# A change to a kernel

A Trainium2 kernel in Tile. Each change is traced through the code before it is run; then its result is given, and at the end why.

## The inputs

From the reference program:

~~~python
D_MODEL = 1024
BATCH = 1
SEQ = 256
DEPTH = 2
GRID_W = 64
CTX_LEN = 256
HEAD_DIM = 64
ATTN_WIDTH = D_MODEL // 2
N_Q_HEADS = ATTN_WIDTH // HEAD_DIM
N_KV_HEADS = N_Q_HEADS // 4
GQA_GROUP = N_Q_HEADS // N_KV_HEADS
KV_WIDTH = N_KV_HEADS * HEAD_DIM
POOL_WINDOWS = (2, 4, 8, 16)
N_POOL_GROUPS = len(POOL_WINDOWS)
POOL_WIDTH = D_MODEL // 4
POOL_GROUP = POOL_WIDTH // N_POOL_GROUPS
N_FOURIER_GROUPS = 4
FOURIER_WIDTH = D_MODEL // 4
FOURIER_GROUP = FOURIER_WIDTH // N_FOURIER_GROUPS
MIX_WIDTH = ATTN_WIDTH + POOL_WIDTH + FOURIER_WIDTH
Q_END = ATTN_WIDTH
K_END = Q_END + KV_WIDTH
KV_END = K_END + KV_WIDTH
POOL_END = KV_END + POOL_WIDTH
IN_WIDTH = POOL_END + FOURIER_WIDTH
D_FF = -(-8 * D_MODEL // (3 * 256)) * 256
Q_BLOCK = 128
ROPE_THETA = 10000.0
EPS = 1e-6
CONV_WIDTH = 512
CONV_K = 31
N_HEADS = 8
QK_DIM = 64
V_DIM = 2 * QK_DIM
ATTN_WIDTH_2 = N_HEADS * V_DIM
QK_COLS = N_HEADS * 2 * QK_DIM
D_FF_2 = 4 * D_MODEL
ROPE_BASE = 10000.0
CONV_OFF = 0
def setup_inputs(seed=0):
    out = dict(first_inputs(seed))
    for name, value in second_inputs(seed + 1).items():
        if name != "x":
            out[name + "_2"] = value
    return out
def setup_inputs(seed=0):
    import zlib
    import numpy as np
    out = dict(_drawn_inputs(seed))
    spreads = {}
    factors = {'b_ada': 2.813,
     'g_mix': 5.12,
     'g_ffn': 3.017,
     'q_gain': 8.0,
     'k_gain': 8.0,
     'pool_scale': 7.207,
     'norm1_g_2': 8.0,
     'b_gate_2': 64.0,
     'q_norm_g_2': 28.929,
     'k_norm_g_2': 25.067,
     'lam_q_2': 3.752,
     'lam_k_2': 3.771,
     'attn_norm_g_2': 64.0,
     'b_dw_2': 64.0,
     'conv_ln_g_2': 64.0,
     'conv_ln_b_2': 64.0,
     'norm2_g_2': 6.733}
    for name, (base, spread) in spreads.items():
        noise = np.random.default_rng([zlib.crc32(name.encode()), seed]).standard_normal(out[name].shape)
        drawn = base * np.exp(spread * noise) if base else spread * noise
        out[name] = __import__('jax').numpy.asarray(drawn.astype(out[name].dtype))
    for name, factor in factors.items():
        out[name] = (out[name] * factor).astype(out[name].dtype)
    return out
~~~

## The kernel

This version passes the check below. Parts that the changes do not touch are left out, as marked.

~~~python
import math
from contextlib import ExitStack
import numpy as np
import concourse.bass as bass
import concourse.tile as tile
from concourse import mybir
from concourse.masks import make_identity
from concourse._compat import with_exitstack
F32 = mybir.dt.float32
F32R = mybir.dt.float32r
AF = mybir.ActivationFunctionType
ALU = mybir.AluOpType
AX = mybir.AxisListType
PSUM = bass.MemoryType.PSUM
P = 128
D = 1024
# ... lines 17 to 24 stand in the diff
        pool = lambda name, bufs, **k: ctx.enter_context(tc.tile_pool(name=name, bufs=bufs, **k))
        self.cp = pool("cp", 1)
        self.raw = pool("raw", 2)
        self.whp = pool("whp", 4)
        self.wlp = pool("wlp", 4)
# ... lines 30 to 37 stand in the diff
            "ti": (pool("ti", 8), 16),
            "th": (pool("th", 8), 16),
            "ta": (pool("ta", 24), 16),
        }
        self.psum = {n: pool("ps" + n, b, space=PSUM) for n, b in
                     (("mm", 3), ("S", 2), ("T", 1), ("po", 1), ("ms", 1))}
# ... lines 44 to 49 stand in the diff
    def sb(self, tag, w=None, dt=F32):
        pool, n = self.pools[tag]
        t = pool.tile([P, n], dt, tag=tag, name=self.nm(tag))
        return t if w is None else t[:, :w]
    def act(self, w=None, dt=F32):
        return self.sb("act", w, dt)
    def ps(self, tag):
        return self.psum[tag].tile([P, 512], F32, tag=tag, name=self.nm("p" + tag))
    def const(self, shape, s, dt=F32):
        return self.cp.tile(shape, dt, tag=s, name=s)
    def layer(self, shape, s, **k):
        return self.lay.tile(shape, F32, tag=s, name=self.nm(s), **k)
    def soon(self):
        return self.tc.high_priority(100000)
    def wunits(self, src):
        nc = self.nc
        kk = src.shape[0] // P
        with self.soon():
            raw = self.raw.tile([P, 2048], F32, tag="raw", name=self.nm("raw"))
            rv = raw[:, : kk * 256].rearrange("p (k n) -> p k n", n=256)
            nc.sync.dma_start(rv, src.rearrange("(k p) n -> p k n", p=P))
        hi, lo = [], []
        k = 0
        while k < kk:
            m = min(4, kk - k)
            with self.soon():
                h = self.whp.tile([P, 1024], F32R, tag="wh", name=self.nm("wh"))
                l = self.wlp.tile([P, 1024], F32R, tag="wl", name=self.nm("wl"))
                r = raw[:, k * 256 : (k + m) * 256]
                nc.scalar.copy(h[:, : m * 256], r)
                nc.vector.tensor_tensor(l[:, : m * 256], r, h[:, : m * 256].bitcast(F32), op=ALU.subtract)
            for i in range(m):
                hi.append(h[:, i * 256 : (i + 1) * 256])
                lo.append(l[:, i * 256 : (i + 1) * 256])
# ... lines 84 to 90 stand in the diff
        n = len(hi)
# ... lines 92 to 107 stand in the diff
        nc = self.nc
        hi, lo = self.wunits(src)
        xh, xl = xs
        n = len(hi)
        for pr in pairs:
            bank = self.ps("mm")
            for jj in range(2):
                o = bank[:, jj * 256 : jj * 256 + 256]
                t = slice((2 * pr + jj) * P, (2 * pr + jj + 1) * P)
                for k in range(n):
                    nc.tensor.matmul(o, lhsT=xh[k][:, t], rhs=hi[k], start=(k == 0), stop=False)
                    nc.tensor.matmul(o, lhsT=xh[k][:, t], rhs=lo[k], start=False, stop=False)
                    nc.tensor.matmul(o, lhsT=xl[k][:, t], rhs=hi[k], start=False, stop=(k == n - 1))
            evac(pr, bank)
    def split(self, hi, lo, src):
        self.nc.scalar.copy(hi, src)
        self.nc.vector.tensor_tensor(lo, src, hi.bitcast(F32), op=ALU.subtract)
    def split_act(self, src, dst, ch, nT):
        x, l = self.act(dt=F32R), self.act(dt=F32R)
        self.split(x, l, src)
        for b in range(len(ch)):
            dst[0].append(x[:, b * nT : (b + 1) * nT])
            dst[1].append(l[:, b * nT : (b + 1) * nT])
    def rpow(self, ss, w, inv, tag):
        m = self.sb(tag, w)
        self.nc.vector.tensor_scalar(m, ss, inv, EPS, op0=ALU.mult, op1=ALU.add)
        r = self.sb(tag, w)
        self.nc.gpsimd.tensor_tensor(r, m, self.mhalf[:, :w], op=ALU.pow)
        return r
    def setup(self):
        nc = self.nc
        self.ident = self.const([P, P], "ident")
        make_identity(nc, self.ident)
# ... lines 141 to 147 left out
        self.cv = {}
    def cond(self, sfx):
        nc, a = self.nc, self.a
        stg = self.sb("tmp")
        nc.gpsimd.dma_start(stg[0:8, 0:P], a["c" + sfx].rearrange("b (k p) -> (b k) p", p=P))
        nc.gpsimd.dma_start(stg[8:16, 0:P], a["c_ctx" + sfx].rearrange("(k p) -> k p", p=P))
        ps = self.ps("ms")
# ... lines 155 to 158 left out
        nc.scalar.activation(t, c, AF.Tanh, scale=0.5)
        u = self.sb("ti")
        nc.vector.scalar_tensor_tensor(u, t, 1.0, c, op0=ALU.add, op1=ALU.mult)
        cv = self.layer([P, KC, 32], "cv", bufs=1)
        nc.gpsimd.memset(cv, 0.0)
        nc.vector.tensor_scalar(cv[:, :, 0:2], u.rearrange("p (s k) -> p k s", s=2), 0.5, None, op0=ALU.mult)
        self.cv[sfx] = cv
    def columns(self, name, parts):
        nc = self.nc
        stg = self.sb("tmp")
        n = 0
        for ap in parts:
            nc.gpsimd.dma_start(stg[n : n + ap.shape[0], 0:P], ap)
            n += ap.shape[0]
        ps = self.ps("ms")
        nc.tensor.transpose(ps[:, :n], stg[:n, :P], self.ident[:n, :n])
# ... lines 175 to 179 left out
    def ada_begin(self, sfx, i, bcol, g1, g2, h1, h2):
        A = self.layer([P, 48, 2], "ada")
        w = self.a["w_ada" + sfx][i]
        for u in (0, 4, 1, 5, 2, 6, 3, 7) + tuple(range(8, 24)):
            v = u // 4
            post = {1: ("sc", g1), 4: ("sc", g2), 2: ("ga", h1), 5: ("ga", h2)}.get(v)
            self.queue.append((A, u, w, sfx, bcol, post))
        return A
    def ada_step(self):
        nc = self.nc
        A, u, w, sfx, bcol, post = self.queue.pop(0)
        with self.soon():
            raw = self.raw.tile([P, 2048], F32, tag="raw", name=self.nm("raw"))
            rv = raw.rearrange("p (k n) -> p k n", n=256)
            nc.sync.dma_start(rv, w[:, u * 256 : (u + 1) * 256].rearrange("(k p) n -> p k n", p=P))
        ps = self.ps("ms")
        for i in range(2):
            for j in range(4):
                k = 2 * j + i
                nc.tensor.matmul(ps[32 * j : 32 * j + 32, :256], lhsT=self.cv[sfx][:, k, :], rhs=rv[:, k, :],
                                 start=(i == 0), stop=(i == 1))
        s = self.sb("po")
        nc.vector.tensor_copy(s, ps[:, :256])
        for t in range(2):
            nc.tensor.transpose(ps[:, 256 + t * P : 256 + (t + 1) * P], s[:, t * P : (t + 1) * P], self.ident)
        r = self.sb("ti", 4).rearrange("p (t s) -> p t s", s=2)
        nc.vector.tensor_reduce(r, ps[:, 256:].rearrange("p (t j q) -> p t q j", t=2, j=4)[:, :, 0:2, :],
                                axis=AX.X, op=ALU.add)
        o = A[:, 2 * u : 2 * u + 2, :]
        nc.vector.tensor_tensor(o, r, bcol[:, 2 * u : 2 * u + 2].unsqueeze(2).to_broadcast([P, 2, 2]), op=ALU.add)
        if post is None:
            return
        kind, v = post
        if kind == "sc":
            c = (2 * u) % 8
            nc.vector.scalar_tensor_tensor(o, o, 1.0, v[:, c : c + 2].unsqueeze(2).to_broadcast([P, 2, 2]),
                                           op0=ALU.add, op1=ALU.mult)
        elif v != 1.0:
            nc.vector.tensor_scalar(o, o, v, None, op0=ALU.mult)
    def tick(self, n=1):
        while n and self.queue:
            self.ada_step()
            n -= 1
    def need(self, A, units):
        while self.queue and any(q[0] is A and q[1] < units for q in self.queue):
            self.ada_step()
    def load_tokens(self, src, c0):
        nc = self.nc
        raw = self.raw.tile([P, 2048], F32, tag="raw", name=self.nm("xr"))
        nc.sync.dma_start(raw.rearrange("p (t d) -> p t d", t=2), src.rearrange("(t p) d -> p t d", p=P))
        for k in range(0, KC, 2):
            ps = self.ps("S")
            for kk in range(2):
                for t in range(2):
                    o = (kk * 2 + t) * P
                    nc.tensor.transpose(ps[:, o : o + P], raw[:, t * D + (k + kk) * P :][:, :P], self.ident)
            for kk in range(2):
                eng = nc.vector.tensor_copy if k % 4 else nc.scalar.copy
                eng(self.xT[k + kk][:, c0 : c0 + T], ps[:, kk * 256 : (kk + 1) * 256])
    def rstd_bcast(self, sq, nt, inv):
        nc = self.nc
        ss = self.ps("S")
        for j in range(nt):
            nc.tensor.matmul(ss[:, j : j + 1], lhsT=sq[:, j * P : (j + 1) * P], rhs=self.ones[:, 0:1],
                             start=True, stop=True)
        r = self.rpow(ss[:, :nt], nt, inv, "ti")
        R = self.ps("T")[:, : nt * P]
        for j in range(nt):
            nc.tensor.matmul(R[:, j * P : (j + 1) * P], lhsT=r[:, j : j + 1].to_broadcast([P, P]), rhs=self.ident,
                             start=True, stop=True)
        return R
    def sumsq(self, tiles, n):
        nc = self.nc
        acc = None
        for k, t in enumerate(tiles):
            sq = self.sb("tmp", n)
            nc.scalar.activation(sq, t[:, :n], AF.Square)
            if acc is None:
                acc = sq
            else:
                nc.vector.tensor_tensor(acc, acc, sq, op=ALU.add)
        return acc
    def norm(self, n, A, scb, shb):
        nc = self.nc
        R = self.rstd_bcast(self.sumsq(self.xT, n), n // P, 1.0 / D)
        hh, hl = [], []
        per = 512 // n
        for k in range(KC):
            if k % per == 0:
                h, l = self.act(dt=F32R), self.act(dt=F32R)
            t = self.sb("tmp", n)
            nc.vector.tensor_tensor(t, self.xT[k][:, :n], R, op=ALU.mult)
            for s in range(n // T):
                c = slice(s * T, (s + 1) * T)
                nc.scalar.activation(t[:, c], t[:, c], AF.Identity, bias=A[:, shb + k, s : s + 1],
                                     scale=A[:, scb + k, s : s + 1])
# ... lines 276 to 280 left out
    def residual(self, k0, ch, ps, A, gb, nT):
        for b, m in enumerate(ch):
            k = k0 + m
            for s in range(nT // T):
                c = slice(s * T, (s + 1) * T)
                self.nc.vector.scalar_tensor_tensor(self.xT[k][:, c], ps[:, b * nT + s * T : b * nT + (s + 1) * T],
                                                    A[:, gb + k, s : s + 1], self.xT[k][:, c],
                                                    op0=ALU.mult, op1=ALU.add)
# ... lines 289 to 302 left out
    def heads(self, ps, n, pr, tab, dup=1):
        nc = self.nc
        G, cs, sn, inner = tab
        w = 2 * n * 64
        out = self.sb("zo")
        z = self.sb("hd", w)
        t3 = lambda x: x.rearrange("p (t c) -> p t c", t=2)
        h3 = lambda x: x.rearrange("p (h d) -> p h d", d=64)
        h4 = lambda x: x.rearrange("p (t h d) -> p t h d", t=2, d=64)
        nc.scalar.copy(t3(z), ps)
        sq = self.sb("hd", w)
        nc.scalar.activation(sq, z, AF.Square)
        ss = self.sb("th", 2 * n)
        nc.vector.tensor_reduce(ss, h3(sq), axis=AX.X, op=ALU.add)
        r = self.rpow(ss, 2 * n, 1.0 / 64, "th")
        y = self.sb("hd", w)
        if pr == 0:
            nc.gpsimd.tensor_tensor(h4(y), h4(z), cs.unsqueeze(2).to_broadcast([P, 2, n, 64]), op=ALU.mult)
            for s in range(2):
                for o in range(32 // inner):
                    a = o * 2 * inner + s * inner
                    b = o * 2 * inner + (1 - s) * inner
                    nc.vector.tensor_tensor(h4(sq)[:, :, :, a : a + inner], h4(z)[:, :, :, b : b + inner],
                                            sn[:, :, a : a + inner].unsqueeze(2).to_broadcast([P, 2, n, inner]),
                                            op=ALU.mult)
            nc.vector.tensor_tensor(y, y, sq, op=ALU.add)
        else:
            nc.gpsimd.tensor_tensor(h3(y), h3(z), G.unsqueeze(1).to_broadcast([P, 2 * n, 64]), op=ALU.mult)
        if dup == 1:
            nc.vector.tensor_tensor(h3(out), h3(y), r.unsqueeze(2).to_broadcast([P, 2 * n, 64]), op=ALU.mult)
        else:
            nc.vector.tensor_tensor(out.rearrange("p (h u d) -> p h u d", u=dup, d=64),
                                    h3(y).unsqueeze(2).to_broadcast([P, 2 * n, dup, 64]),
                                    r.unsqueeze(2).unsqueeze(3).to_broadcast([P, 2 * n, dup, 64]), op=ALU.mult)
        return out
    def to_feat(self, zs, c):
        ps = self.ps("ms")
        n = len(zs) * T
        for j in range(2 * len(zs)):
            self.nc.tensor.transpose(ps[:, j * P : (j + 1) * P], zs[j // 2][:, (j % 2) * 256 + c * P :][:, :P], self.ident)
        t = self.act()
        self.nc.scalar.copy(t[:, :n], ps[:, :n])
        return t
    def softmax_raw(self, qT, kT, half, q0, k0):
        nc = self.nc
        nk = 512 - k0
        d = slice(half * 64, half * 64 + 64)
        S = self.ps("S")[:, :nk]
        nc.tensor.matmul(S, lhsT=qT[d, q0 : q0 + P], rhs=kT[d, k0:512], start=True, stop=True)
        mx = self.sb("ta", 1)
        nc.vector.tensor_reduce(mx, S, axis=AX.X, op=ALU.max)
        nm = self.sb("ta", 1)
        nc.vector.tensor_scalar(nm, mx, -0.125, None, op0=ALU.mult)
        p = self.sb("ap", nk)
        rs = self.sb("ta", 1)
        nc.scalar.activation(p, S, AF.Exp, bias=nm, scale=0.125, accum_out=rs)
        ri = self.sb("ta", 1)
        nc.vector.reciprocal(ri, rs)
        return p, ri
    def transpose_p(self, p):
        nk = p.shape[1]
        ps = self.ps("T")
# ... lines 365 to 370 stand in the diff
    def block1_params(self, i):
        a = self.a
        pc = self.columns("p1", [self.rows(a["b_ada"][i]), self.rows(a["g_mix"][i]), self.rows(a["g_ffn"][i]),
                                 self.rows(a["pool_scale"][i])])
        return pc, self.ada_begin("", i, pc, pc[:, 48:56], pc[:, 56:64], 1.0, 0.5)
    def block1(self, i, pc, A):
        nc, a = self.nc, self.a
        upd = i == 0
        nT = 512 if upd else T
        streams = [0, 1] if upd else [0]
        self.need(A, 8)
        tabq = self.rope_tables(self.rope1, a["q_gain"][i], 16)
        tabk = self.rope_tables(self.rope1, a["k_gain"][i], 16)
        h = self.norm(512, A, 8, 0)
        w = a["w_in"][i]
        V = self.act()
        zk = []
        def ev_kv(pr, ps):
            p3 = ps.rearrange("p (t c) -> p t c", t=2)
            nc.scalar.copy(V[:, pr * 256 : pr * 256 + 256].rearrange("p (t c) -> p t c", t=2), p3[:, :, 128:256])
# ... lines 391 to 419 stand in the diff
        wg, wd = a["w_gate_up"][i], a["w_down"][i]
        F = wg.shape[1] // 2
        f0 = 0
        for nb in (8, 8, 6):
            fa = ([], [])
            for pr in range(nb // 2):
                col = (f0 + 2 * pr) * P
                us = []
                def ev_g(ch, ps):
                    t = self.sb("tmp")
                    nc.scalar.activation(t, ps, AF.Tanh, scale=0.5)
                    nc.vector.scalar_tensor_tensor(t, t, 1.0, ps, op0=ALU.add, op1=ALU.mult)
                    us.append(t)
                def ev_u(ch, ps):
                    t = us.pop(0)
                    nc.vector.tensor_tensor(t, t, ps, op=ALU.mult)
                    self.split_act(t, fa, ch, nT)
                self.proj(wg[:, col : col + 256], f, nT, ev_g)
                self.proj(wg[:, F + col : F + col + 256], f, nT, ev_u)
            for c in range(4):
                self.proj(wd[f0 * P : (f0 + nb) * P, c * 256 : c * 256 + 256], fa, nT,
                          lambda ch, ps, c=c: self.residual(c * 2, ch, ps, A, 40, nT))
            f0 += nb
    def attend1(self, c, qT, kT, V, streams, m):
# ... lines 444 to 470 stand in the diff
        for g in range(2):
            self.nc.gpsimd.dma_start(wb[g * 64 : g * 64 + 64, g * 64 : g * 64 + 64], src[g])
        return wb
    def pool_mix(self, i, up, streams, m, scol):
        nc, a = self.nc, self.a
        n = len(streams) * T
        band = [self.act() for _ in range(4)]
        for t in range(2):
            for b in range(2):
                nc.gpsimd.dma_start(band[t * 2 + b], a["band"][t * P : (t + 1) * P, b * 512 : (b + 1) * 512])
        for c in range(2):
            ps = self.ps("ms")
            for s in streams:
                for t in range(2):
                    for g in range(2):
                        nc.tensor.matmul(ps[g * 64 : g * 64 + 64, s * T : (s + 1) * T],
                                         lhsT=up[s][:, t * 256 + c * P + g * 64 :][:, :64],
                                         rhs=band[t * 2 + c][:, g * T : (g + 1) * T], start=(t == 0), stop=(t == 1))
            d = self.sb("tmp", n)
# ... lines 490 to 493 left out
            nc.scalar.activation(d, py, AF.Copy, scale=scol[:, c : c + 1])
            x, l = self.act(n, F32R), self.act(n, F32R)
            self.split(x, l, d)
            m[0][4 + c], m[1][4 + c] = x, l
    def fourier_mix(self, i, uf, streams, m):
        nc, a = self.nc, self.a
        n = len(streams) * T
        dft = [self.act() for _ in range(2)]
        for t in range(2):
            nc.gpsimd.dma_start(dft[t], a["dft"][t * P : (t + 1) * P, :])
        dc = self.sb("po")
# ... lines 505 to 510 left out
            M = self.sb("po")
            nc.vector.tensor_copy(M, pm[:, :256])
            py = self.ps("po")[:, :n]
# ... lines 514 to 517 left out
                q = self.sb("tmp")
# ... lines 519 to 532 left out
    def block2(self, i, pc, wd, A):
        nc, a = self.nc, self.a
        upd = i == 0
        nT = 512 if upd else T
        ns = nT // T
# ... lines 538 to 543 left out
        bg, lng, lnb, ang = hb[:, 0:16], hb[:, 16:20], hb[:, 20:24], hb[:, 24:25]
        bdw = pc[:, 80:84]
        nc.vector.tensor_scalar(wd[:, :124], wd[:, :124], 0.5, None, op0=ALU.mult)
        tabq = self.rope_tables(self.rope2, a["q_norm_g_2"][i], 32)
        tabk = self.rope_tables(self.rope2, a["k_norm_g_2"][i], 32)
        lq, lk = self.sb("po", P), self.sb("po", P)
# ... lines 550 to 556 left out
        lam = self.layer([P, 1], "lam")
        nc.vector.tensor_tensor(lam, le[:, 0:1], le[:, 1:2], op=ALU.subtract)
        nc.vector.tensor_scalar(lam, lam, lam_init, None, op0=ALU.add)
        h = self.norm(512, A, 8, 0)
        w = a["w_in_2"][i]
        zp, zc = [], [None] * 4
        def glu(cp):
            ts = []
            def ev_g(ch, ps):
                t = self.act()
                nc.scalar.activation(t, ps, AF.Tanh, scale=0.5)
                ts.append(t)
            def ev_a(ch, ps):
                z = ts.pop(0)
                nc.vector.scalar_tensor_tensor(z, z, 1.0, ps, op0=ALU.add, op1=ALU.mult)
                for b in range(len(ch)):
                    zp.append(z[:, b * nT : (b + 1) * nT])
            self.proj(w[:, 512 + cp * 256 : 512 + cp * 256 + 256], h, nT, ev_g)
            self.proj(w[:, cp * 256 : cp * 256 + 256], h, nT, ev_a)
        def tap(c, t):
            if zc[c] is None:
                zc[c] = self.act(nT)
            av = zc[c].rearrange("p (s q) -> p s q", q=T)
            zv = zp[c].rearrange("p (s q) -> p s q", q=T)
            wt = wd[:, t * 4 + c : t * 4 + c + 1]
            d = t - 15
            if d == 0:
                nc.vector.tensor_scalar(av, zv, wt, bdw[:, c : c + 1], op0=ALU.mult, op1=ALU.add)
                return
            lo, hi = max(0, -d), min(T, T - d)
            nc.vector.scalar_tensor_tensor(av[:, :, lo:hi], zv[:, :, lo + d : hi + d], wt, av[:, :, lo:hi],
                                           op0=ALU.mult, op1=ALU.add)
        glu(0)
        glu(1)
        for c in range(4):
# ... lines 592 to 618 stand in the diff
        for c in range(4):
            nc.tensor.matmul(M, lhsT=self.lnw, rhs=zc[c], start=(c == 0), stop=(c == 3))
        for c in range(4):
            nc.vector.tensor_tensor(zc[c], zc[c], M, op=ALU.subtract)
        R = self.rstd_bcast(self.sumsq(zc, n), n // P, 1.0 / 512)
        cm = ([], [])
        for c in range(4):
            y = zc[c]
            nc.vector.tensor_tensor(y, y, R, op=ALU.mult)
            nc.scalar.activation(y, y, AF.Identity, bias=lnb[:, c : c + 1], scale=lng[:, c : c + 1])
            t = self.sb("tmp", n)
            nc.scalar.activation(t, y, AF.Tanh)
            nc.vector.scalar_tensor_tensor(y, t, 1.0, y, op0=ALU.add, op1=ALU.mult)
            x, l = self.act(n, F32R), self.act(n, F32R)
# ... lines 633 to 661 stand in the diff
            self.split(x, l, f)
            ax[0].append(x)
            ax[1].append(l)
        m = ([], [])
        def ev_m(ch, ps):
            t, u = ga.pop(0), uc.pop(0)
            gated(t, ps)
            nc.vector.tensor_tensor(t, t, u, op=ALU.add)
            self.split_act(t, m, ch, nT)
        for cp in range(4):
            self.proj(a["w_attn_out_2"][i][:, cp * 256 : cp * 256 + 256], ax, nT, ev_m)
        self.need(A, 12)
        for c in range(4):
            self.proj(a["w_out_2"][i][:, c * 256 : c * 256 + 256], m, nT,
                      lambda ch, ps, c=c: self.residual(c * 2, ch, ps, A, 16, nT))
        self.need(A, 20)
        f = self.norm(nT, A, 32, 24)
        self.need(A, 24)
        w1, w2 = a["w_mlp1_2"][i], a["w_mlp2_2"][i]
        for b in range(4):
            fa = ([], [])
            def ev(ch, ps):
                t = self.sb("tmp")
                nc.scalar.activation(t, ps, AF.Relu)
                nc.gpsimd.tensor_tensor(t, t, t, op=ALU.mult)
                self.split_act(t, fa, ch, nT)
            for pr in range(4):
                self.proj(w1[:, b * 1024 + pr * 256 : b * 1024 + pr * 256 + 256], f, nT, ev)
            for c in range(4):
                self.proj(w2[b * 1024 : (b + 1) * 1024, c * 256 : c * 256 + 256], fa, nT,
# ... lines 692 to 733 stand in the diff
        self.cond("")
        p10 = self.block1_params(0)
        self.load_tokens(a["x"][0], 0)
        self.load_tokens(a["ctx"][0], T)
        ropes = []
        for n in ("rope_1", "rope_2"):
            c = self.const([P, 2, 2, 64], n)
            nc.gpsimd.dma_start(c, a[n].rearrange("r (t p) d -> p r t d", p=P))
            ropes.append((c[:, 0], c[:, 1]))
# ... lines 743 to 750 left out
        if STOP >= 3:
            self.load_tokens(a["ctx_2"][0], T)
# ... lines 753 to 756 left out
        for t in range(2):
            for kh in range(2):
                ps = self.ps("S")
                for k in range(4):
                    nc.tensor.transpose(ps[:, k * P : (k + 1) * P], self.xT[kh * 4 + k][:, t * P : (t + 1) * P], self.ident)
                o = self.sb("tmp")
                nc.scalar.copy(o, ps)
# ... lines 764 to 767 left out
def shape_constants():
    L, HD, GW = 256, 64, 64
    t = np.arange(L)
    row, col = (t // GW).astype(np.float32), (t % GW).astype(np.float32)
# ... lines 772 to 777 left out
    for g, w in enumerate((2, 4, 8, 16)):
        lo, hi = np.clip(t - w // 2, 0, L), np.clip(t + w - w // 2, 0, L)
# ... lines 780 to 782 left out
    ang = 2 * np.pi * (np.outer(t, t) % L) / L
    dft = np.concatenate([np.cos(ang), np.sin(ang)], 1)
    c = np.arange(HD)
    ang = 2 * np.pi * (np.outer(c, c) % HD) / HD
# ... lines 787 to 809 left out
~~~

## The check

Each version is built for the chip and then run in the instruction-level simulator with its race detector on. The run must end, and the outputs must be finite and agree with the reference within bounds. A version can fail by a data race, a semaphore race, a deadlock, NaN or inf, wrong values, a read of memory that it has not written, or a refusal by the build. The simulator fills memory that was never written with NaN and refuses most reads of bytes that still belong to an earlier tile. Tile gives a tile its slot at its first write; tiles of one tag take their slots in the order in which the code first writes them, while other ready work may be reordered; a deadlock over slots is found when the kernel is built. The race detector takes semaphore waits and drains, with what follows from them, as order. Queue order serves between TensorE's matmuls and transposes, except in the row-tile case below; on another engine it does not order a compute instruction's write after an earlier compute instruction's read, whatever the distance. It also counts as data races, when nothing orders them, two engines on one PSUM bank and 32-partition quadrant, reads included; two matmuls from different row tiles of one tiling mode into one bank and quadrant; and two Pool instructions in which different Q7 cores both read or both write the same 16 partitions, the cores being counted from each operand's start partition. A wait on an engine's compute instruction covers its earlier compute instructions. Most reads of SBUF or PSUM bytes last written under another tensor's name are refused, padding included.

## Change 1, to the kernel above

~~~diff
--- before.py
+++ after.py
@@ -17,8 +17,9 @@
 KC = 8
 T = 256
 EPS = 1e-6
-NACT = 43
+NACT = 40
 STOP = 4
+LAG = 2
 class Net:
     def __init__(self, ctx, tc, a, out):
         self.tc, self.nc, self.a, self.out = tc, tc.nc, a, out
@@ -30,8 +31,8 @@
         self.lay = pool("lay", 2)
         self.pools = {
             "act": (pool("act", NACT), 512),
-            "tmp": (pool("tmp", 6), 512),
-            "ap": (pool("ap", 7), 512),
+            "tmp": (pool("tmp", 5), 512),
+            "ap": (pool("ap", 11), 512),
             "hd": (pool("hd", 4), 512),
             "zo": (pool("zo", 3), 512),
             "po": (pool("po", 4), 256),
@@ -44,6 +45,8 @@
         self.n = 0
         self.queue = []
         self.bg = []
+        self.units = []
+        self.late = []
     def nm(self, s):
         self.n += 1
         return f"{s}_{self.n}"
@@ -84,7 +87,7 @@
             k += m
         self.tick()
         return hi, lo
-    def proj(self, src, xs, nT, evac):
+    def proj(self, src, xs, nT, evac, runs=None):
         nc = self.nc
         hi, lo = self.wunits(src)
         xh, xl = xs
@@ -92,16 +95,20 @@
         per = 512 // nT
         banks = [self.ps("mm") for _ in range(2 // per)]
         outs = [banks[i // per][:, (i % per) * nT : (i % per + 1) * nT] for i in range(2)]
-        step = 4 if per == 1 else n
-        for k0 in range(0, n, step):
+        if runs is None:
+            runs = [range(0, min(4, n)), range(4, n)]
+        order = [k for r in runs for k in r]
+        if per == 2:
+            runs = [order]
+        for run in runs:
             for i in range(2):
                 o = outs[i]
                 w = slice(i * P, (i + 1) * P)
-                for k in range(k0, min(n, k0 + step)):
+                for k in run:
                     a, b = xh[k][:, :nT], xl[k][:, :nT]
-                    nc.tensor.matmul(o, lhsT=hi[k][:, w], rhs=a, start=(k == 0), stop=False)
+                    nc.tensor.matmul(o, lhsT=hi[k][:, w], rhs=a, start=(k == order[0]), stop=False)
                     nc.tensor.matmul(o, lhsT=hi[k][:, w], rhs=b, start=False, stop=False)
-                    nc.tensor.matmul(o, lhsT=lo[k][:, w], rhs=a, start=False, stop=(k == n - 1))
+                    nc.tensor.matmul(o, lhsT=lo[k][:, w], rhs=a, start=False, stop=(k == order[-1]))
         for b, bank in enumerate(banks):
             evac(list(range(b * per, b * per + per)), bank)
     def projt(self, src, xs, pairs, evac):
@@ -365,6 +372,34 @@
         for c in range(nk // P):
             self.nc.tensor.transpose(ps[:, c * P : (c + 1) * P], p[:, c * P : (c + 1) * P], self.ident)
         return ps[:, :nk].rearrange("p (c q) -> p c q", q=P)
+    def pump(self, n):
+        for _ in range(n):
+            if not self.units:
+                break
+            a, b, c = self.units.pop(0)
+            a()
+            self.late.append((b, c))
+            self.stage()
+        if not self.units and n >= 100:
+            while any(x is not None for x in self.late):
+                self.stage(True)
+            self.late = []
+    def stage(self, drain=False):
+        L = self.late
+        nb = [i for i, x in enumerate(L) if x is not None and x[0] is not None]
+        if nb and (drain or len(nb) > LAG):
+            i = nb[0]
+            L[i][0]()
+            L[i] = (None, L[i][1])
+        nb = [i for i, x in enumerate(L) if x is not None and x[0] is not None]
+        nc_ = [i for i, x in enumerate(L) if x is not None and x[0] is None]
+        if nc_ and (len(nc_) > 1 or not nb):
+            i = nc_[0]
+            if L[i][1] is not None:
+                L[i][1]()
+            L[i] = None
+        while L and L[0] is None:
+            L.pop(0)
     def background(self, n):
         for _ in range(min(n, len(self.bg))):
             self.bg.pop(0)()
@@ -391,29 +426,33 @@
             zk.append(self.heads(p3[:, :, 0:128], 2, pr, tabk, dup=2))
         self.projt(w[:, 512:768], h, [0, 1], ev_kv)
         kT = [self.to_feat(zk, g) for g in range(2)]
+        m = ([None] * KC, [None] * KC)
         qT = []
         for gq in range(2):
             zq = []
             self.projt(w[:, gq * 256 : gq * 256 + 256], h, streams,
                        lambda pr, ps: zq.append(self.heads(ps.rearrange("p (t c) -> p t c", t=2), 4, pr, tabq)))
             qT += [self.to_feat(zq, cc) for cc in range(2)]
-        m = ([None] * KC, [None] * KC)
+            for c in range(2 * gq, 2 * gq + 2):
+                self.attend1(c, qT[c], kT[gq], V, streams, m)
+            self.pump(6)
         up, uf = [], []
         def side(col, dst):
             dst += [self.act() for _ in streams]
             self.projt(w[:, col : col + 256], h, streams, lambda pr, ps: nc.scalar.copy(dst[pr], ps))
-        self.attend1(0, qT[0], kT[0], V, streams, m)
         side(768, up)
-        self.attend1(1, qT[1], kT[0], V, streams, m)
+        self.pump(6)
         side(1024, uf)
-        self.attend1(2, qT[2], kT[1], V, streams, m)
+        self.pump(4)
         self.pool_mix(i, up, streams, m, pc[:, 64:66])
-        self.attend1(3, qT[3], kT[1], V, streams, m)
+        self.pump(4)
         self.fourier_mix(i, uf, streams, m)
+        self.pump(100)
         self.need(A, 12)
         for c in range(4):
             self.proj(a["w_out"][i][:, c * 256 : c * 256 + 256], m, nT,
-                      lambda ch, ps, c=c: self.residual(c * 2, ch, ps, A, 16, nT))
+                      lambda ch, ps, c=c: self.residual(c * 2, ch, ps, A, 16, nT),
+                      runs=[(0, 1, 2), (4, 5, 6, 7), (3,)])
         self.need(A, 20)
         f = self.norm(nT, A, 32, 24)
         self.need(A, 24)
@@ -444,27 +483,37 @@
         nc = self.nc
         g = c // 2
         x, l = self.act(dt=F32R), self.act(dt=F32R)
-        for s in streams:
+        m[0][c], m[1][c] = x, l
+        def group(s):
             k0 = s * T
             nkc = (512 - k0) // P
-            po = self.ps("po")[:, :T]
-            for half in range(2):
-                PT = [self.sb("ap") for _ in range(nkc // 2)]
-                for j in range(2):
-                    p, ri = self.softmax_raw(qT, kT, half, s * T + j * P, k0)
-                    nc.gpsimd.tensor_scalar(p, p, ri, None, op0=ALU.mult)
-                    tp = self.transpose_p(p)
-                    for b in range(nkc // 2):
-                        nc.scalar.copy(PT[b].rearrange("p (c q) -> p c q", q=T)[:, :, j * P : (j + 1) * P],
-                                       tp[:, 2 * b : 2 * b + 2, :])
+            st = {}
+            def pv():
+                po = self.ps("po")[:, :T]
                 for kc in range(nkc):
                     t = k0 // P + kc
-                    nc.tensor.matmul(po[half * 64 : half * 64 + 64, :],
-                                     lhsT=V[:, t * P + g * 64 : t * P + g * 64 + 64],
-                                     rhs=PT[kc // 2][:, (kc % 2) * T : (kc % 2 + 1) * T],
-                                     start=(kc == 0), stop=(kc == nkc - 1))
-            self.split(x[:, s * T : (s + 1) * T], l[:, s * T : (s + 1) * T], po)
-        m[0][c], m[1][c] = x, l
+                    for half in range(2):
+                        nc.tensor.matmul(po[half * 64 : half * 64 + 64, :],
+                                         lhsT=V[:, t * P + g * 64 : t * P + g * 64 + 64],
+                                         rhs=st["pt", half][kc // 2][:, (kc % 2) * T : (kc % 2 + 1) * T],
+                                         start=(kc == 0), stop=(kc == nkc - 1))
+                self.split(x[:, s * T : (s + 1) * T], l[:, s * T : (s + 1) * T], po)
+            for j in range(2):
+                for half in range(2):
+                    def A(j=j, half=half):
+                        p, ri = self.softmax_raw(qT, kT, half, s * T + j * P, k0)
+                        nc.vector.tensor_scalar(p, p, ri, None, op0=ALU.mult)
+                        st[j, half] = p
+                    def B(j=j, half=half):
+                        if j == 0:
+                            st["pt", half] = [self.sb("ap") for _ in range(nkc // 2)]
+                        tp = self.transpose_p(st[j, half])
+                        for b in range(nkc // 2):
+                            nc.scalar.copy(st["pt", half][b].rearrange("p (c q) -> p c q", q=T)[:, :, j * P : (j + 1) * P],
+                                           tp[:, 2 * b : 2 * b + 2, :])
+                    self.units.append((A, B, pv if j and half else None))
+        for s in streams:
+            group(s)
     def blockdiag(self, src):
         wb = self.sb("po", P)
         self.nc.gpsimd.memset(wb, 0.0)
@@ -592,27 +641,52 @@
             for t in [15] + [t for t in range(31) if t != 15]:
                 self.bg.append(lambda c=c, t=t: tap(c, t))
         am = []
-        def qkv(hp):
+        def gate(base, cp):
+            ts = []
+            def ev(ch, ps):
+                t = self.act()
+                for b, m in enumerate(ch):
+                    c = base + cp * 2 + m
+                    o = slice(b * nT, (b + 1) * nT)
+                    nc.scalar.activation(t[:, o], ps[:, o], AF.Tanh, scale=0.5, bias=bg[:, c : c + 1])
+                ts.append(t)
+            col = 4096 + (base // 8) * 1024 + cp * 256
+            self.proj(w[:, col : col + 256], h, nT, ev)
+            return ts
+        def gated(t, ps):
+            nc.vector.scalar_tensor_tensor(t, t, 1.0, ps, op0=ALU.add, op1=ALU.mult)
+        p3 = lambda ps: ps.rearrange("p (t c) -> p t c", t=2)
+        ga = []
+        def heads_group(hp):
             zk, zq = [], []
-            p3 = lambda ps: ps.rearrange("p (t c) -> p t c", t=2)
             c = hp * 256
-            self.projt(w[:, 2048 + c : 2304 + c], h, [0, 1], lambda pr, ps: zk.append(self.heads(p3(ps), 4, pr, tabk)))
-            kT = [self.to_feat(zk, hh) for hh in range(2)]
+            st = {}
+            def k_():
+                self.projt(w[:, 2048 + c : 2304 + c], h, [0, 1], lambda pr, ps: zk.append(self.heads(p3(ps), 4, pr, tabk)))
+                st["k"] = [self.to_feat(zk, hh) for hh in range(2)]
+            def q_():
+                self.projt(w[:, 1024 + c : 1280 + c], h, range(ns),
+                           lambda pr, ps: zq.append(self.heads(p3(ps), 4, pr, tabq)))
+                st["q"] = [self.to_feat(zq, hh) for hh in range(2)]
+            def v_():
+                V = [self.act() for _ in range(2)]
+                self.projt(w[:, 3072 + c : 3328 + c], h, [0, 1], lambda pr, ps: nc.scalar.copy(V[pr], ps))
+                for hh in range(2):
+                    self.attend2(hh, st["q"][hh], st["k"][hh], V, ns, am, lam, ang)
+            return [k_, q_, v_]
+        for f in heads_group(0):
+            f()
             self.background(4)
-            self.projt(w[:, 1024 + c : 1280 + c], h, range(ns), lambda pr, ps: zq.append(self.heads(p3(ps), 4, pr, tabq)))
-            qT = [self.to_feat(zq, hh) for hh in range(2)]
-            self.background(4)
-            V = [self.act() for _ in range(2)]
-            self.projt(w[:, 3072 + c : 3328 + c], h, [0, 1], lambda pr, ps: nc.scalar.copy(V[pr], ps))
-            self.background(4)
-            return qT, kT, V
-        cur = qkv(0)
         for hp in range(4):
-            qT, kT, V = cur
-            for hh in range(2):
-                if hh == 0 and hp < 3:
-                    cur = qkv(hp + 1)
-                self.attend2(hh, qT[hh], kT[hh], V, ns, am, lam, ang)
+            fill = heads_group(hp + 1) if hp < 3 else []
+            fill.append(lambda: ga.extend(gate(8, hp)))
+            n = 4 * ns
+            for q, f in enumerate(fill):
+                self.pump(n * (q + 1) // (len(fill) + 1) - n * q // (len(fill) + 1))
+                f()
+                self.background(4)
+            self.pump(n - n * len(fill) // (len(fill) + 1))
+        self.pump(100)
         self.background(len(self.bg))
         n = nT
         M = self.ps("T")[:, :n]
@@ -633,29 +707,13 @@
             self.split(x, l, y)
             cm[0].append(x)
             cm[1].append(l)
-        def gate(base, cp):
-            ts = []
-            def ev(ch, ps):
-                t = self.act()
-                for b, m in enumerate(ch):
-                    c = base + cp * 2 + m
-                    o = slice(b * nT, (b + 1) * nT)
-                    nc.scalar.activation(t[:, o], ps[:, o], AF.Tanh, scale=0.5, bias=bg[:, c : c + 1])
-                ts.append(t)
-            col = 4096 + (base // 8) * 1024 + cp * 256
-            self.proj(w[:, col : col + 256], h, nT, ev)
-            return ts
-        def gated(t, ps):
-            nc.vector.scalar_tensor_tensor(t, t, 1.0, ps, op0=ALU.add, op1=ALU.mult)
-        uc, ga = [], []
+        uc = []
         for cp in range(4):
             ts = gate(0, cp)
             uc += ts
             ts = list(ts)
             self.proj(a["w_conv_out_2"][i][:, cp * 256 : cp * 256 + 256], cm, nT,
                       lambda ch, ps: gated(ts.pop(0), ps))
-        for cp in range(4):
-            ga += gate(8, cp)
         ax = ([], [])
         for f in am:
             x, l = self.act(nT, F32R), self.act(nT, F32R)
@@ -692,42 +750,57 @@
                           lambda ch, ps, c=c: self.residual(c * 2, ch, ps, A, 40, nT))
     def attend2(self, hh, qT, kT, V, ns, am, lam, ang):
         nc = self.nc
-        af = self.act(ns * T)
-        for s in range(ns):
+        st = {}
+        def group(s):
             k0 = s * T
             nkc = (512 - k0) // P
-            po = self.ps("po")
+            nk = nkc * P
+            lo = {}
+            def post():
+                o = self.sb("po")
+                nc.scalar.copy(o, lo["po"][:, :256])
+                sq = self.sb("po")
+                ss = self.sb("ta", 2)
+                nc.scalar.activation(sq, o, AF.Square)
+                nc.vector.tensor_reduce(ss, sq.rearrange("p (j d) -> p j d", d=P), axis=AX.X, op=ALU.add)
+                r = self.rpow(ss, 2, 1.0 / P, "ta")
+                nc.vector.tensor_tensor(o.rearrange("p (j d) -> p j d", d=P), o.rearrange("p (j d) -> p j d", d=P),
+                                        r.unsqueeze(2).to_broadcast([P, 2, P]), op=ALU.mult)
+                pt = self.ps("T")
+                for j in range(2):
+                    nc.tensor.transpose(pt[:, j * P : (j + 1) * P], o[:, j * P : (j + 1) * P], self.ident)
+                nc.scalar.activation(st["af"][:, s * T : (s + 1) * T], pt[:, :256], AF.Copy, scale=ang)
             for j in range(2):
-                q0 = s * T + j * P
-                p1, r1 = self.softmax_raw(qT, kT, 0, q0, k0)
-                p2, r2 = self.softmax_raw(qT, kT, 1, q0, k0)
-                lr = self.sb("ta", 1)
-                nc.vector.tensor_tensor(lr, r2, lam, op=ALU.mult)
-                nc.gpsimd.tensor_scalar(p2, p2, lr, None, op0=ALU.mult)
-                nc.vector.scalar_tensor_tensor(p1, p1, r1, p2, op0=ALU.mult, op1=ALU.subtract)
-                tp = self.transpose_p(p1)
-                W = self.sb("ap", nkc * P)
-                nc.scalar.copy(W.rearrange("p (c q) -> p c q", q=P), tp)
-                for kc in range(nkc):
-                    t = k0 // P + kc
-                    nc.tensor.matmul(po[:, j * P : (j + 1) * P], lhsT=W[:, kc * P : (kc + 1) * P],
-                                     rhs=V[t // 2][:, (t % 2) * 256 + hh * P :][:, :P],
-                                     start=(kc == 0), stop=(kc == nkc - 1))
-                self.background(3)
-            o = self.sb("po")
-            nc.scalar.copy(o, po[:, :256])
-            sq = self.sb("po")
-            ss = self.sb("ta", 2)
-            nc.scalar.activation(sq, o, AF.Square)
-            nc.vector.tensor_reduce(ss, sq.rearrange("p (j d) -> p j d", d=P), axis=AX.X, op=ALU.add)
-            r = self.rpow(ss, 2, 1.0 / P, "ta")
-            nc.vector.tensor_tensor(o.rearrange("p (j d) -> p j d", d=P), o.rearrange("p (j d) -> p j d", d=P),
-                                    r.unsqueeze(2).to_broadcast([P, 2, P]), op=ALU.mult)
-            pt = self.ps("T")
-            for j in range(2):
-                nc.tensor.transpose(pt[:, j * P : (j + 1) * P], o[:, j * P : (j + 1) * P], self.ident)
-            nc.scalar.activation(af[:, s * T : (s + 1) * T], pt[:, :256], AF.Copy, scale=ang)
-        am.append(af)
+                def A(j=j):
+                    if s == 0 and j == 0:
+                        st["af"] = self.act(ns * T)
+                        am.append(st["af"])
+                    q0 = s * T + j * P
+                    p1, r1 = self.softmax_raw(qT, kT, 0, q0, k0)
+                    p2, r2 = self.softmax_raw(qT, kT, 1, q0, k0)
+                    lr = self.sb("ta", 1)
+                    nc.vector.tensor_tensor(lr, r2, lam, op=ALU.mult)
+                    nc.vector.tensor_scalar(p2, p2, lr, None, op0=ALU.mult)
+                    nc.vector.scalar_tensor_tensor(p1, p1, r1, p2, op0=ALU.mult, op1=ALU.subtract)
+                    lo[j] = p1
+                def B(j=j):
+                    tp = self.transpose_p(lo[j])
+                    lo["W", j] = self.sb("ap", nk)
+                    nc.scalar.copy(lo["W", j].rearrange("p (c q) -> p c q", q=P), tp)
+                def C(j=j):
+                    if j == 0:
+                        lo["po"] = self.ps("po")
+                    for kc in range(nkc):
+                        t = k0 // P + kc
+                        nc.tensor.matmul(lo["po"][:, j * P : (j + 1) * P], lhsT=lo["W", j][:, kc * P : (kc + 1) * P],
+                                         rhs=V[t // 2][:, (t % 2) * 256 + hh * P :][:, :P],
+                                         start=(kc == 0), stop=(kc == nkc - 1))
+                    if j == 1:
+                        post()
+                    self.background(3)
+                self.units.append((A, B, C))
+        for s in range(ns):
+            group(s)
     def run(self):
         nc, a = self.nc, self.a
         self.setup()
~~~

### Trace

1. The diff, hunk by hunk.
   - Pools: `NACT` 43 → 40, `tmp` 6 → 5, `ap` 7 → 11. New names are `LAG`, `self.units` and `self.late`.
   - `proj`: a `runs` argument; start and stop follow `order`. It touches the `mm` banks.
   - `pump` and `stage`: deferred closures A, B, C.
   - `block1`: attention is queued, pumped between projections, and `w_out` takes its own `runs`.
   - `attend1`: A, B and `pv`. Tags `ap`, `ta` and `act`, banks S, T and po; one Pool multiply moves to VectorE.
   - `block2`: `gate` and `gated` move up, and `ga` is filled inside the head loop. Tag `act`.
   - `attend2`: A, B, C and `post`. Tags `ap`, `po`, `ta` and `act`.

2. Space. A 512-wide fp32 slot is 2048 bytes per partition. The change is −3·2048 − 1·2048 + 4·2048 = 0 bytes. The total does not grow.

3. `proj`. Does any order lose a start or a stop? For `nT`=512, `per`=1, the two outputs lie in two banks. With runs (0,1,2), (4..7), (3,), start falls at k=0 and stop at k=3. For `n`=4 the second run is `range(4, 4)`, which is empty, so stop falls at k=3. For `nT`=256 the line `runs = [order]` finishes i=0 before i=1 starts in the same bank. A later start clears only flags of a finished sum, as the Trainium skill's PSUM page states (bits, not data). Closed.

4. `stage` lag. After A0 and A1 nothing runs. A2 brings B0, since 3 > LAG. A3 brings B1, then C0. In general, after A_k, B_(k-2) and C_(k-3) are done. With `drain`, each call runs a B, a C or both until all entries are None, so the loop ends. Closed.

5. `ap` in `attend1`. At B(0,0) of a next group with s=0: three p tiles, four PT tiles of the old group, two new ones, 9 in all. `pv` then frees four. 9 ≤ 11. In `attend2`: three p1 and two W, 5, or two p1, one W, p1 and p2, also 5. Closed.

6. `pv` interleaves the two halves in one po bank. Outputs are at partitions 0-63 and 64-127, different quadrants, with K=128 in both. The zero region is per bank and quadrant, so the start of half 1 leaves half 0's bits alone. The po bank is held between C(j=0) and C(j=1), and no other C runs between them, as the list is in order. Closed.

7. The multiply by `ri` or `lr` on VectorE: an SBUF tensor and a [P,1] SBUF scalar, written in SBUF. Legal.

8. `tmp` at 5. Printed uses hold at most two at a time: `us` with `per`=1, and `acc` with `sq`. Uses in the lines left out cannot be counted. No fault shows.

9. `act` in `block1`, i=0. After both side projections `h` (16) is free. In `pool_mix`, 22 units have run A and 19 C. Live: V 1, kT 1, qT 2, up 2, uf 2, finished x/l pairs 4, bands 4, pool x/l 4, 20 in all. Even with h it is 36. Closed.

10. `act` in `block2`, i=0, head loop. `h` holds 16, as `per = 512 // n` = 1 gives an h and an l per k. The conv holds 5 (zp and zc together) until tap 124. `gate` gives 2 tiles per call, because `evac` runs once per bank with `per`=1.
    At hp=2 the pumps are 1, 2, 1, 2, 2. Before the gate A21 and C18 are done, so af0..af4 are written. Live: 16 + 5 + 5 + 4 (ga) + 4 (kT[1], qT[1], V of hp 2) + 6 (hp 3) = 40. The gate wants 2 more, 42.
    Is that a deadlock? A22 and A23 take no `act` slot, and S and `ap` are free for them. They can be placed ahead of the waiting Tanh and end the lives of kT[1] and qT[1]. The gate then fits at 40.
    Next, af5 in C21 finds 16+5+5+6+2+6 = 40. The count of taps by C20 is 12+48+63 = 123; the last one needs no slot and frees zp[3]. This closes too, by reordered work.

11. hp=3. At its gate: 16 + zc 4 + am 6 + ga 8 + 4 = 38, then af6 makes 39. After `self.pump(100)`, af7 is written and kT, qT and V are dead. Live: h 16, zc 4, am 8, ga 8 = 36.

12. After the pump, the loop over c with `x, l = self.act(n, F32R), self.act(n, F32R)` and `self.split(x, l, y)`, where `y = zc[c]`:
    - c=0: 36 + 2 = 38, zc[0] ends, 37.
    - c=1: 39, then 38.
    - c=2: 40, then 39.
    - c=3: x takes slot 40 and l needs slot 41.
    
    `split` writes x by the ScalarE copy, then l by `tensor_tensor(lo, src, hi.bitcast(F32), op=ALU.subtract)`, which reads zc[3]. So zc[3] cannot end before l is written.

13. Can other ready work free a slot, as in step 10? Each holder in turn:
    - h, 16: read last by `gate(0, cp)` in the `uc` loop. Each call's Tanh writes new `act` tiles, first written after l in code order, so these wait behind l and the call's two `mm` banks stay held; with three banks the later calls' matmuls, which read h, cannot run. For cp=3 those tiles begin seven further on.
    - am, 8: read by `self.split(x, l, f)` in the `ax` loop, into new `act` tiles later still.
    - ga, 8: popped in `ev_m`, whose projection takes `ax`.
    - cm, 7 so far: read by the `w_conv_out_2` projection, which contracts over all four chunks. Its last products need chunk 3's l, and its evacuation needs a gate tile.
    - zc[3], 1: needs l.
    
    16+8+8+7+1 = 40, every slot. None can be released before l gets one. It is a closed cycle that no reordering breaks.

14. Does the version before fit? There `ga` was filled after `cm` was used: 16+8+1+8 = 33 at this point, and with `uc` 16+8+8+8 = 40, below 43. The count agrees with a passing kernel. The new placement of `ga` adds 8, while `NACT` fell by 3.

15. i=1 for comparison: `nT`=256, ga is 4 tiles, giving 16+8+4+1+8 = 37 at the same place. It fits; only i=0 fails, and `STOP = 4` with `upd = i == 0` suggests that case is built.

16. Weighing. No race, illegal operand or wrong index was found. The fault that stands is the `act` shortage at c=3, 41 tiles for 40 slots. It depends on printed lines and holds on every schedule, and a slot deadlock is found when the kernel is built. The forecast is a deadlock in `block2` at i=0.

Verdict before the run: it deadlocks (chance of passing: 5 in 100).

### Result

The version deadlocked.

~~~text
DeadlockException: Deadlock detected!
Tile pmm_2803_13618 (needed by I-13631, InstMatmult from kernel.py::109) is waiting for a slot of tag 'mm' of pool 'psmm' (bufs=3); all of that tag's slots are held by pmm_2791_13539, pmm_2792_13540, pmm_2802_13617.
Tile act_2781_13508 (needed by I-13510, InstTensorTensor from kernel.py::131) is waiting for a slot of tag 'act' of pool 'act' (bufs=40); all of that tag's slots are held by act_1749_9313, act_1750_9314, act_1752_9321, act_1753_9322, act_1755_9329, act_1756_9330, act_1758_9337, act_1759_9338, act_1761_9345, act_1762_9346, act_1764_9353, act_1765_9354, act_1767_9361, act_1768_9362, act_1770_9369, act_1771_9370, act_1893_10189, act_2022_10803, act_2072_10974, act_2073_10976, act_2111_11076, act_2258_11747, act_2307_11916, act_2308_11918, act_2346_12018, act_2434_12334, act_2493_12690, act_2542_1 [cut]
Tile wh_2827_13781 (needed by I-13783, InstTensorCopy from kernel.py::82) is waiting for a slot of tag 'wh' of pool 'whp' (bufs=4); all of that tag's slots are held by wh_2796_13595, wh_2805_13647, wh_2807_13651, wh_2818_13729.
Tile raw_2840_13877 (needed by I-13878, InstDMACopy from kernel.py::73) is waiting for a slot of tag 'raw' of pool 'raw' (bufs=2); all of that tag's slots are held by raw_2826_13779, raw_2835_13843.
If the tiles on a line above must be live at the same time, raise bufs= for their tag or give some of them another tag.
  line 880, in kernel: build(nc, arrays)
  line 872, in build: with tile.TileContext(nc, schedule_with_timeline_sim=True) as tc:
~~~

## Trying a fix

Steps 11 to 14 found it: act_2781_13508, wanted by the InstTensorTensor at line 131, is that l, with bufs=40 all held; the list is cut. The later gates would push 40 to 48, so all of cm must leave `act`; `ap`, idle after the pump, has 11 equal slots.

~~~diff
--- before.py
+++ after.py
@@ -704,5 +704,5 @@
             nc.scalar.activation(t, y, AF.Tanh)
             nc.vector.scalar_tensor_tensor(y, t, 1.0, y, op0=ALU.add, op1=ALU.mult)
-            x, l = self.act(n, F32R), self.act(n, F32R)
+            x, l = self.sb("ap", n, F32R), self.sb("ap", n, F32R)
             self.split(x, l, y)
             cm[0].append(x)
~~~

At i=0 `act` then starts at 36, falls to 32 as zc ends, and reaches exactly 40 with eight `uc` tiles. h then ends, and ax needs at most 33. `ap` holds 8 of 11 after all attention tiles are finished, and no space is added. The exact fit leaves no spare slot, and blocks not reached before the stop, i=1 among them, could hide another fault; recounted there, the demand stays at or below 40. Chance of passing: 84 in 100.

The patched version passed the check.

The run confirms that `act` closes at 40 slots with `cm` in `ap`; the patched version was not run on a chip. It cures the fault for the check and keeps every part of the change; for a while `ap` has 3 slots left instead of 11. "so all of cm must leave `act`" is too strong: filling `ga` after the `w_conv_out_2` projections would also peak at 16+8+8+8 = 40, but gives up the early gates.

## Why change 1 failed

The deciding rule comes from the check's statement of Tile: a tile gets its slot at its first write and tiles of one tag are first written in code order, so with all 40 slots held at l no later gate tile can pass it; without its Tanh the three `mm` banks stay full, and the gate matmuls that would end the life of `h` cannot run. Before the change, `ga` was filled only after `cm` had been used and `NACT` was 43, so this place held 33 tiles and the `uc` loop 40.

On a chip. The build stops while the instructions are being ordered, so no program exists and nothing reaches a chip.

The trace in hindsight. The forecast was right. Steps 12 and 13 decided it: the count of 41 tiles at c=3, and the check that no holder of the 40 slots can be released before l. They hold, and so do the recounts in steps 14 and 15. The doubt in step 10, whether reordered work lets the hp=2 gate and af5 through, is settled: the blocked tile comes later, and the patched version, whose head loop is unchanged, passes with 40 slots. Step 8 left unprinted `tmp` uses open; the pass shows that 5 slots are enough for this check.

To carry over. When a change produces long-lived tiles earlier or lowers their tag's `bufs`, recount the live tiles at every later first write of that tag, and check whether each holder's last reader itself waits behind that write.
